# A change to a kernel

A Trainium2 kernel in raw Bass. Each change is traced through the code before it is run; then its result is given, and at the end why.

## The inputs

From the reference program:

~~~python
D_MODEL = 1024
BATCH = 1
SEQ = 256
DEPTH = 1
HEAD_DIM = 64
DIL_PAIRS = ((128, 1), (512, 4), (2048, 16))
DIL_HEADS_PER_GROUP = 4
DIL_HEADS = DIL_HEADS_PER_GROUP * len(DIL_PAIRS)
DIL_WIDTH = DIL_HEADS * HEAD_DIM
DIL_OUT_WIDTH = DIL_HEADS_PER_GROUP * HEAD_DIM
SWA_WINDOW = 128
SWA_Q_HEADS = 8
SWA_KV_HEADS = 2
SWA_Q_WIDTH = SWA_Q_HEADS * HEAD_DIM
SWA_KV_WIDTH = SWA_KV_HEADS * HEAD_DIM
ROPE_THETA = 500000.0
ROPE_DIM = HEAD_DIM // 4
D_FF = 4 * D_MODEL
BLOCK = 128
EPS = 1e-6
NEG = -1e30
IN_SIZES = (DIL_WIDTH, DIL_WIDTH, DIL_WIDTH, SWA_Q_WIDTH, SWA_KV_WIDTH, SWA_KV_WIDTH, D_MODEL, D_MODEL)
IN_WIDTH = sum(IN_SIZES)
DEPTH_2 = 2
MIX_WIDTH = D_MODEL
DIFF_WIDTH = MIX_WIDTH // 2
DIFF_HEADS = DIFF_WIDTH // (2 * HEAD_DIM)
SWA_WIDTH = MIX_WIDTH - DIFF_WIDTH
SWA_Q_HEADS_2 = SWA_WIDTH // HEAD_DIM
SWA_GROUP = SWA_Q_HEADS_2 // SWA_KV_HEADS
WINDOW = 128
D_FF_2 = ((8 * D_MODEL // 3 + 127) // 128) * 128
ROPE_THETA_2 = 10000.0
LN_EPS = 1e-5
def setup_inputs(seed=0):
    out = dict(first_inputs(seed))
    for name, value in second_inputs(seed + 1).items():
        if name != "x":
            out[name + "_2"] = value
    return out
def setup_inputs(seed=0):
    import zlib
    import numpy as np
    out = dict(_drawn_inputs(seed))
    spreads = {}
    factors = {'ln1_g': 8.0,
     'q_norm_a': 8.0,
     'k_norm_a': 8.0,
     'q_norm_b': 8.0,
     'k_norm_b': 8.0,
     'sinks': 64.0,
     'ln2_g': 9.488,
     'diff_lambda_2': 2.891,
     'diff_subln_g_2': 8.0,
     'swa_sink_2': 64.0}
    for name, (base, spread) in spreads.items():
        noise = np.random.default_rng([zlib.crc32(name.encode()), seed]).standard_normal(out[name].shape)
        drawn = base * np.exp(spread * noise) if base else spread * noise
        out[name] = __import__('jax').numpy.asarray(drawn.astype(out[name].dtype))
    for name, factor in factors.items():
        out[name] = (out[name] * factor).astype(out[name].dtype)
    return out
~~~

## The kernel

This version passes the check below. Parts that the changes do not touch are left out, as marked.

~~~python
import math
from contextlib import ExitStack
import numpy as np
import concourse.bass as bass
from concourse import mybir
P = 128
TOK = 256
TT = TOK // P
DM = 1024
KD = DM // P
HD = 64
N1 = 5120
# ... lines 13 to 15 left out
OA_W = DIL_SLOTS * HD
# ... lines 17 to 19 left out
FF2 = 2816
LAYERS = 2
KV = 2
# ... lines 23 to 35 left out
BW = 512
# ... lines 37 to 46 left out
NORMS = ((24, 0), (24, 0), (10, QB1), (10, QB1))
MLP_S = FF1 // BW
FFN_H = BW // 2
FFN_S = FF2 // FFN_H
P_SQ, P_SKV, P_DQ, P_DK, P_DV, P_ALL = 0, 2, 3, 5, 7, 9
U_BRANCH = 2 * S1
U_WOUT1 = U_BRANCH + 3
U_MLP = U_WOUT1 + 4
# ... lines 55 to 58 left out
L_UNITS = L_FFN2 + 3 * FFN_S
U_ALL = U_LAYER + LAYERS * L_UNITS
UNITS = 16
XT1 = 4
QK1_TILES, QK2_TILES = 17, 13
# ... lines 64 to 69 stand in the diff
TURN_DQ, TURN_DK, VALUES_0, VALUES_1, FIRST_OUT, HEADS_0 = 3, 7, 10, 14, 15, 21
ATT_HI = {0: 6, 2: 7, 4: 8, 6: 9, 9: 10, 12: 11, 15: 12, 17: 13, 19: 14}
ATT_LO = {0: (6, 0), 1: (6, 1), 2: (7, 0), 3: (7, 1), 4: (8, 0), 5: (8, 1), 8: (9, 0), 9: (9, 1), 11: (10, 0), 12: (10, 1),
          16: (11, 0), 17: (11, 1), 18: (12, 0), 19: (12, 1), 20: (13, 0), 21: (13, 1), 24: (14, 0)}
ATT_ROPES = {0: (P_DQ, 0), 2: (P_DQ, 1), 4: (P_DK, 0), 6: (P_DK, 1)}
def mlp_up(s):
# ... lines 76 to 81 stand in the diff
    return 3 * s + 4 if s < FFN_S - 1 else 3 * s + 2
FIRST_RING, RING = (0, 1, 2, 3, 4), (2, 3, 5, 6, 0, 1)
SLOT_OF = [FIRST_RING[u % 5] if u < U_MLP else RING[(u - U_MLP) % 6] for u in range(U_ALL)]
def earlier(u):
    return max((v for v in range(u) if SLOT_OF[v] == SLOT_OF[u]), default=None)
# ... lines 87 to 96 left out
AX = mybir.AxisListType
def build(nc, x, positions, ln1_g, w_in, q_norm_a, k_norm_a, q_norm_b, k_norm_b, sinks, w_branch_a,
# ... lines 99 to 106 left out
    w_up_r = w_up[0].rearrange("(k p) n -> p k n", p=P)
# ... lines 108 to 115 left out
    with ctx:
        def sb(name, shape, dt=F32, at=None):
            if at is None:
                return ctx.enter_context(nc.sbuf_tensor(name, shape, dt))
            return nc.alloc_sbuf_tensor_at(name, shape, dt, offset=at)
        def sem(name):
            return ctx.enter_context(nc.semaphore(name))
        KB = 1024
        little_at = 16512
        at_xres = 229312 - 194 * KB
        at_xt, at_ht, at_spare = at_xres + 8 * KB, at_xres + 24 * KB, at_xres + 32 * KB
# ... lines 127 to 129 left out
        at_tail = at_att + 45 * KB
        hi_at = [at_ring + 16 * KB * j for j in range(4)] + [at_ht, at_gates, at_tail]
        raw_at = [a + 8 * KB for a in hi_at]
        assert raw_at[4] == at_spare and at_tail + 16 * KB <= at_att + 62 * KB
        raw = [sb(f"raw{j}", [P, UB], at=a) for j, a in enumerate(raw_at)]
# ... lines 135 to 142 stand in the diff
        ln_b = sb("ln_b", [P, DM], at=at_ln + 4 * KB)
        rope = sb("rope", [P, 4, 8 * ROPE2], at=at_rope)
        gates = sb("gates", [P, TT, 2 * DM], at=at_gates)
        proj1 = sb("proj1", [P, TT, QKV1], at=at_att)
        qkt1 = sb("qkt1", [P, QK1_TILES, TOK], at=at_att + 24 * KB)
        ebuf1 = [sb(f"ebuf1_{j}", [P, 3 * TOK], at=at_att + (41 + 3 * j) * KB) for j in range(3)]
        ptb1 = [sb(f"ptb1_{j}", [P, 3 * TOK], at=at_att + (50 + 3 * j) * KB) for j in range(2)]
        square1 = sb("square1", [P, 2 * DIL_W], at=at_att + 56 * KB)
        oat_hi = sb("oat_hi", [P, TT, TOK], F32R, at=at_att + 56 * KB)
        oat_lo = sb("oat_lo", [P, TT, TOK], F32R, at=at_att + 58 * KB)
        normed = sb("normed", [P, TT, DM], at=at_att)
        squares = sb("squares", [P, TT, DM], at=at_att)
# ... lines 155 to 160 stand in the diff
        ptb2 = [sb(f"ptb2_{j}", [P, 2 * TOK], at=at_att + (38 + 2 * j) * KB) for j in range(2)]
        maps = sb("maps", [P, HALF, TOK], at=at_ln)
        cos2 = sb("cos2", [P, 2, TT, HD], at=at_att + 42 * KB)
        sin2 = sb("sin2", [P, 2, TT, HD], at=at_att + 43 * KB)
        ot_hi = sb("ot_hi", [P, KD, TOK], F32R, at=at_ht)
# ... lines 166 to 174 left out
        ident = little("ident", [P, P])
# ... lines 176 to 198 left out
        scratch = little("scratch", [P, 1])
# ... lines 200 to 216 left out
        ps = ctx.enter_context(nc.psum_tensor("ps", [P, 8, BW], F32))
# ... lines 218 to 226 left out
        lo_done = sem("lo_done")
        used = sem("used")
# ... lines 229 to 269 left out
        hid_act = sem("hid_act")
        hid_ready = sem("hid_ready")
        hid_tr = sem("hid_tr")
        branch_tile0 = sem("branch_tile0")
        ht_hi_done = sem("ht_hi_done")
        ht_lo_done = sem("ht_lo_done")
        res_ready = sem("res_ready")
        mean_ready = sem("mean_ready")
        var_ready = sem("var_ready")
# ... lines 279 to 284 stand in the diff
                sp.wait_ge(used, EARLIER[u] + 1)
            sp.dma_start(dst, src).then_inc(loaded[SLOT_OF[u]], 32)
        def rows_of(u, k=4):
            return raw[SLOT_OF[u]][:, :].rearrange("p (k n) -> p k n", k=k)
        def load_strip(sp, u, w, col):
            for j in range(2):
# ... lines 291 to 297 stand in the diff
                for c in range(2):
                    sp.dma_start(rows_of(u + j)[:, :, c * FFN_H:(c + 1) * FFN_H],
                                 w[:, 4 * j:4 * j + 4, c * FF2 + s * FFN_H:c * FF2 + (s + 1) * FFN_H]
                                 ).then_inc(loaded[SLOT_OF[u + j]], 16)
        def load_window_rows(sp, u, l, col):
            if EARLIER[u] is not None:
                sp.wait_ge(used, EARLIER[u] + 1)
            for r in range(KV):
                row = BW + r * 4 * HD
                sp.dma_start(rows_of(u)[r * HD:(r + 1) * HD, :, :],
                             w_out_2[l, row:row + 4 * HD, col:col + BW].rearrange("(g d) n -> d g n", d=HD)
                             ).then_inc(loaded[SLOT_OF[u]], 16)
# ... lines 310 to 328 left out
        def _(sp):
            sp.dma_start(xres[:, 0, :], x_r[:, 0, :]).then_inc(x_loaded[0], 16)
            sp.dma_start(g_rows[:, :], ln1_g[0, :].rearrange("(k p) -> k p", p=P)).then_inc(g_rows_loaded, 16)
            for u in range(2):
                sp.dma_start(rows_of(u)[:, 0:2, :], w_in_r[:, 4 * u:4 * u + 2, 0:BW]).then_inc(half_loaded[u], 16)
                sp.dma_start(rows_of(u)[:, 2:4, :], w_in_r[:, 4 * u + 2:4 * u + 4, 0:BW]).then_inc(loaded[SLOT_OF[u]], 32)
# ... lines 335 to 339 left out
                load_rows(sp, U_BRANCH + 1 + j, wb_r[:, 2 * j:2 * j + 2, :])
            for s in range(2):
                load_strip(sp, U_WOUT1 + 2 * s, w_out_r, s * BW)
            sp.dma_start(ln_g[:, :], ln2_g[0, :].partition_broadcast(P)).then_inc(g_loaded, 16)
# ... lines 344 to 350 stand in the diff
            for j in range(2):
                load_rows(sp, mlp_down(MLP_S - 1) + j, w_down_r[MLP_S - 1, :, 2 * j:2 * j + 2, :])
            for l in range(LAYERS):
# ... lines 354 to 365 left out
            for t in range(TT):
                for h in range(2):
                    cols = slice(h * BW, (h + 1) * BW)
                    sp.wait_ge(xt_src, 4 * (XT1 + XT1 * LAYERS) + 2 * t + h + 1)
                    sp.dma_start(out_r[:, t, cols], xres[:, t, cols]).then_inc(stored, 16)
            sp.wait_ge(stored, 32 * TT)
        def scaled_hi(act, u, blocks):
            j = SLOT_OF[u]
            for b in blocks:
                cols, k = slice(b * BW, (b + 1) * BW), 4 * (u % 2) + b
                m = act.activation(whi[j][:, cols], raw[j][:, cols], ACT.Copy, scale=g_cols[:, k:k + 1])
            return m
        def scaled_lo(dve, u, blocks):
            j = SLOT_OF[u]
            for b in blocks:
                cols, k = slice(b * BW, (b + 1) * BW), 4 * (u % 2) + b
# ... lines 382 to 384 left out
        def half_split_hi(act, u, h):
            act.wait_ge(half_loaded[u] if h == 0 else loaded[SLOT_OF[u]], 16 if h == 0 else 32)
            scaled_hi(act, u, (2 * h, 2 * h + 1)).then_inc(half_hi if h == 0 else hi_done, 1)
        def half_split_lo(dve, u, h):
            dve.wait_ge(half_hi if h == 0 else hi_done, u + 1)
            scaled_lo(dve, u, (2 * h, 2 * h + 1)).then_inc(half_lo if h == 0 else lo_done, 1)
        def split_hi(act, u):
            j = SLOT_OF[u]
            act.wait_ge(loaded[j], 32 * TURN[u])
            if u < U_BRANCH:
                scaled_hi(act, u, range(4)).then_inc(hi_done, 1)
                return
            act.activation(whi[j][:, :], raw[j][:, :], ACT.Copy).then_inc(hi_done, 1)
        def split_lo(dve, u):
            j = SLOT_OF[u]
            dve.wait_ge(hi_done, u + 1)
            if u < U_BRANCH:
                scaled_lo(dve, u, range(4)).then_inc(lo_done, 1)
                return
            dve.tensor_tensor(wlo[j][:, :], raw[j][:, :], whi[j][:, :].bitcast(F32), ALU.subtract).then_inc(lo_done, 1)
        def split_lo_half(dve, u, h):
            j, part = SLOT_OF[u], slice(h * UB // 2, (h + 1) * UB // 2)
            dve.wait_ge(hi_done, u + 1)
            if u < U_BRANCH:
                m = scaled_lo(dve, u, (2 * h, 2 * h + 1))
            else:
                m = dve.tensor_tensor(wlo[j][:, part], raw[j][:, part], whi[j][:, part].bitcast(F32), ALU.subtract)
            if h == 1:
                m.then_inc(lo_done, 1)
# ... lines 414 to 510 left out
        def read_strip(act, done, parts, banks, func, scale):
            act.wait_ge(used, done)
            for t in range(TT):
                for col, width, dst in parts:
                    src, d = ps[:, banks[t], col:col + width], dst(t)
                    if len(d.shape) == 3:
                        src = src.rearrange("p (g d) -> p g d", d=HD)
# ... lines 518 to 594 left out
        def layer_exps(act, l, f):
            act.wait_ge(top_ready, UNITS * (l + 1) + f + 1)
            i, e = f % 4, ebuf2[f % 3]
            for r in range(KV):
                if f < HALF:
                    n, src = TOK + 1, e[:, r, 0:TOK + 1]
                else:
                    n, src = TOK, layer_set(f)[:, r, 0:TOK]
                m = act.activation(e[:, r, 0:n], src, ACT.Exp, bias=ntop[:, i, r:r + 1], accum_out=den[:, i, r:r + 1])
            m.then_inc(e_ready, 1)
        def layer_read_pt(act, l, f):
# ... lines 606 to 608 left out
            else:
                act.activation(maps[:, f - HALF, :], ps[:, 6, 0:TOK], ACT.Copy).then_inc(pt_out, 1)
# ... lines 611 to 624 left out
        def layer_read_qk(act, l, e, bank, tile, m):
            act.wait_ge(qk_tr, QK1_BANKS + QK2_BANKS * l + e + 1)
            act.activation(qkt2[:, tile:tile + m, :], ps[:, bank, 0:m * TOK].rearrange("p (k n) -> p k n", k=m),
                           ACT.Copy).then_inc(qk_out, 1)
        def read_window_v(act, l, t):
            act.wait_ge(rope_read, 8 * l + 3 + t)
            act.activation(proj2[:, t, SV2:SV2 + KV * HD], ps[:, 6 + t, KV * HD:2 * KV * HD], ACT.Copy).then_inc(v_read, 1)
        def read_diff_v(act, l, u, t):
            if t == 0:
                act.wait_ge(dv_tile, l + 1)
            else:
                act.wait_ge(used, u + L_PROJ + P_ALL)
            act.activation(proj2[:, t, DV2:DV2 + BW], ps[:, t, :], ACT.Copy).then_inc(v_read, 1)
        def heads_act(act, n, t):
            act.wait_ge(xt_tr, 4 * n + 2 * t + 2)
            act.activation(ot_hi[:, 0:4, t * P:(t + 1) * P], ps[:, 2 + t, :].rearrange("p (k n) -> p k n", k=4),
                           ACT.Copy).then_inc(xt_hi_done, 2)
        def head_square(act, i):
            heads, col = NORMS[i]
            if i > 0:
                act.wait_ge(head_ss, i)
            act.drain()
            act.activation(square1[:, 0:heads * HD], proj1[:, i % 2, col:col + heads * HD], ACT.Square).then_inc(head_sq, 1)
        def rms_act(act, i, toks=range(TT)):
            for t in toks:
                if i > 0:
                    act.wait_ge(res_ready, t + 1)
                act.activation(normed[:, t, :], xres[:, t, :], ACT.Square,
                               accum_out=mv[:, t, 1:2]).then_inc(rms_sum, 1)
        def norm_act(act, q, t):
# ... lines 655 to 697 stand in the diff
            act.wait_ge(g_ready, 1)
            half_split_hi(act, 0, 0)
            xt_act(act, 0, toks=(0,), halves=(1,))
            half_split_hi(act, 0, 1)
# ... lines 702 to 746 left out
            xt_act(act, 2, toks=(1,))
            split_hi(act, U_WOUT1 + 3)
            split_hi(act, mlp_up(0))
            rms_act(act, 1, (0,))
            split_hi(act, mlp_up(0) + 1)
# ... lines 752 to 771 stand in the diff
            for l in range(LAYERS):
                u, g, n = U_LAYER + L_UNITS * l, MLP_S + 2 * FFN_S * l, XT1 * (l + 1)
                ffn_act(act, u, g, 2 * l, (u + L_PROJ, u + L_PROJ + 1))
                norm_act(act, 3 * l, 0)
# ... lines 776 to 822 left out
        def branch_b_dve(dve, t):
            tok = slice(t * P, (t + 1) * P)
# ... lines 825 to 827 left out
        def xt_dve(dve, n, tiles=KD, toks=range(TT), banks=XT_BANKS, halves=range(2)):
            for t in toks:
                for b in halves:
                    m = min(4, tiles - 4 * b)
                    ks, tok = slice(4 * b, 4 * b + m), slice(t * P, (t + 1) * P)
# ... lines 833 to 866 left out
        def read_out(dve, u):
            dve.wait_ge(o_ready, u + 1)
            o, (h, qt) = ps[:, 6, :], unit1(u)
            if u < HALF:
                cols = [h * HD]
            else:
                cols = [OA_W + (4 * r + h) * HD for r in range(KV)]
# ... lines 874 to 877 left out
        def rotate_out(dve, l, part, t, bank, ready):
            heads = 2 if part == P_SKV else 8
            col = {P_SQ: SQ2, P_SKV: SK2, P_DQ: 0, P_DK: DK2}[part]
# ... lines 881 to 899 left out
        def rope_tables2(dve):
            for j, scale in enumerate((SCALE, 1.0)):
                for h in range(2):
                    cols = slice(h * ROPE2, (h + 1) * ROPE2)
# ... lines 904 to 937 left out
        def layer_out_dve(dve, l, f):
            dve.wait_ge(o_act, UNITS * l + f + 1)
            g, t = window_unit(f)
            tok = slice(t * P, (t + 1) * P)
            dve.tensor_tensor(ot_lo[:, 4 + g, tok], ps[:, 7, 0:P], ot_hi[:, 4 + g, tok].bitcast(F32),
                              ALU.subtract).then_inc(o_out, 1)
        def sub_norm(dve, l, f):
# ... lines 945 to 948 left out
            if h == 3:
                dve.drain().then_inc(xt_src, 2)
        def heads_dve(dve, n, t):
            tok = slice(t * P, (t + 1) * P)
            dve.wait_ge(xt_hi_done, 4 * n + 2 * t + 2)
            dve.tensor_tensor(ot_lo[:, 0:4, tok], ps[:, 2 + t, :].rearrange("p (k n) -> p k n", k=4),
                              ot_hi[:, 0:4, tok].bitcast(F32), ALU.subtract).then_inc(xt_lo_done, 2)
        def sum_squares(dve, i):
            heads = NORMS[i][0]
            dve.wait_ge(head_sq, i + 1)
            dve.tensor_reduce(ssum[:, 0:heads], square1[:, 0:heads * HD].rearrange("p (h d) -> p h d", d=HD),
                              AX.X, ALU.add).then_inc(head_ss, 1)
        def norm_heads(dve, i):
            heads, col = NORMS[i]
# ... lines 963 to 966 left out
            dve.drain()
# ... lines 968 to 973 left out
            dve.drain()
# ... lines 975 to 979 left out
        def rms_dve(dve, i, toks=range(TT)):
            dve.wait_ge(g_loaded, 16)
            for t in toks:
                dve.wait_ge(rms_rstd, 2 * i + t + 1)
                for h in range(2):
# ... lines 985 to 1024 stand in the diff
                if t == h == 1:
                    dve.wait_ge(used, u + 1)
                elif t == 1 and not ffn:
                    dve.wait_ge(used, u)
                else:
                    dve.wait_ge(y_done, y + 2 * t + h + 1)
                dve.scalar_tensor_tensor(xs, src, (0.5 if ffn else 1.0) / ALPHA, xs, ALU.mult, ALU.add,
                                         accum_out=sums[:, t, h:h + 1])
            def mean(t):
                dve.drain()
                dve.tensor_scalar(nmean[:, t:t + 1], sums[:, t, 0:1], sums[:, t, 1:2], -1.0 / DM,
                                  ALU.add, ALU.mult).then_inc(mean_ready, 1)
                dve.drain()
            def centre(t):
                dve.scalar_tensor_tensor(cent[:, t, :], xres[:, t, :], nmean[:, t:t + 1], ln_g[:, :], ALU.add, ALU.mult)
            def scale(t):
                dve.drain()
                dve.wait_ge(lrs_ready, 2 * q + t + 1)
                for h in range(2):
                    cols = slice(h * BW, (h + 1) * BW)
                    dve.scalar_tensor_tensor(xres[:, t, cols], cent[:, t, cols], lrs[:, t:t + 1], ln_b[:, cols],
                                             ALU.mult, ALU.add).then_inc(xt_src, 1)
# ... lines 1047 to 1062 left out
        def angles(dve):
# ... lines 1064 to 1066 left out
            dve.drain()
# ... lines 1068 to 1104 left out
        def _(dve):
# ... lines 1106 to 1150 left out
            dve.drain().then_inc(xt_src, 8)
            dve.wait_ge(gate_half, S1 - S1_GATES)
            dve.wait_ge(used, U_BRANCH + 1)
# ... lines 1154 to 1158 left out
            for t in range(TT):
                if t == 0:
                    dve.wait_ge(branch_tile0, 1)
                else:
                    split_lo(dve, U_WOUT1 + 1)
                    xt_dve(dve, 2, toks=(0,))
                    dve.wait_ge(used, U_BRANCH + 3)
                dve.tensor_tensor(mix_b[:, t, :], ps[:, 4 + 2 * t:6 + 2 * t, :].rearrange("p b n -> p (b n)"),
                                  gates[:, t, DM:2 * DM], ALU.mult)
                dve.drain()
                dve.tensor_tensor(mixed[:, t, :], mixed[:, t, :], mix_b[:, t, :], ALU.add).then_inc(xt_src, 2)
# ... lines 1170 to 1172 left out
            def add_branches(t, h, done):
                cols = slice(h * BW, (h + 1) * BW)
                if done is not None:
                    dve.wait_ge(*done)
# ... lines 1177 to 1180 left out
            add_branches(0, 1, (y_done, 1)).then_inc(res_ready, 1)
            rms_dve(dve, 1, (0,))
            split_lo(dve, mlp_up(0) + 1)
            add_branches(1, 1, (used, U_WOUT1 + 4)).then_inc(res_ready, 1)
            xt_dve(dve, 3, toks=(0,))
# ... lines 1186 to 1205 stand in the diff
                for h in range(2):
                    cols = slice(h * BW, (h + 1) * BW)
                    if t == h == 1:
                        dve.wait_ge(used, U_LAYER)
                    else:
                        dve.wait_ge(y_done, 1 + 2 * t + h + 1)
                    dve.tensor_tensor(xres[:, t, cols], xres[:, t, cols], ps[:, 4 + 2 * t + h, :],
                                      ALU.add).then_inc(xt_src, 1)
# ... lines 1214 to 1251 left out
        def tile_mm(pe, hi, lo, k, u, b, t, bank, start, stop, width=BW):
            o, tok = ps[:, bank, 0:width], slice(t * P, (t + 1) * P)
            pe.matmul(o, hi[:, k, tok], block_of(whi, u, b, width), start=start, stop=False)
            pe.matmul(o, hi[:, k, tok], block_of(wlo, u, b, width), start=False, stop=False)
            return pe.matmul(o, lo[:, k, tok], block_of(whi, u, b, width), start=False, stop=stop)
# ... lines 1257 to 1272 left out
        def xt_half_pe(pe, n, t, b, src, tiles=KD, banks=XT_BANKS):
# ... lines 1274 to 1280 left out
        def first_tile(pe, n, u, t, bank, before_last=None):
            o, tok = ps[:, bank, :], slice(t * P, (t + 1) * P)
# ... lines 1283 to 1298 left out
        def pairs_of_first_tile(pe, q, what):
            o, tok, u = ps[:, 0, :], slice(0, P), q // 2
# ... lines 1301 to 1328 left out
        def first_strip(pe, n, src, u, turned=1, banks=XT_BANKS, tile=None):
# ... lines 1330 to 1509 left out
        def strip_piece(pe, l, u, p):
# ... lines 1511 to 1518 left out
            if t == 0 and k % 4 == 0:
                pe.wait_ge(lo_done, v + k // 4 + 1)
            m = tile_mm(pe, xt_hi, xt_lo, k, v + k // 4, k % 4, t, t, k == 0, k == KD - 1)
            if t == 1 and k % 4 == 3:
                m.then_inc(used, 1)
            if t == 0 and k == KD - 1:
                m.then_inc(dv_tile if part == 2 else rope_tile, 1)
        def wout_piece(pe, l, v, h, k0, t, k, start):
# ... lines 1527 to 1532 left out
            if t == k == 0:
                pe.wait_ge(lo_done, v + 1)
            m = tile_mm(pe, ot_hi, ot_lo, k0 + k, v, k, t, 4 * h + t, start and k == 0, not start and k == 3)
            if t == 1 and k == 3:
                m.then_inc(used, 1)
            return m
        def heads_pe(pe, n, t, l):
            pe.wait_ge(xt_src, 4 * n + 2 * t + 2)
            pe.wait_ge(e_ready, UNITS * (l + 2) - 1)
# ... lines 1542 to 1572 stand in the diff
                        for t in range(TT):
                            m = down_tile(pe, u, k, h, t, first and i == k == 0, False, 2 * i + k, par)
                m.then_inc(used, 1)
        def ffn_pe(pe, u, g, f, n, late=None, banks=XT_BANKS):
# ... lines 1577 to 1599 stand in the diff
            for t in range(TT):
# ... lines 1601 to 1618 stand in the diff
            for _ in range(12):
                pe.transpose(ps[:, 3, 0:P], ident[:, :], ident[:, :])
            pe.wait_ge(g_rows_loaded, 16)
            pe.transpose(ps[:, 0, 0:KD], g_rows[:, :], ident[0:KD, 0:KD]).then_inc(g_turned, 1)
# ... lines 1623 to 1665 left out
            for t in range(TT):
                pe.wait_ge(xt_lo_done, 6 + 2 * t)
                for j in range(2):
                    u = U_BRANCH + 1 + j
                    if t == 0:
                        pe.wait_ge(lo_done, u + 1)
# ... lines 1672 to 1677 left out
                    if t == 1:
                        m.then_inc(used, 1)
                    if t == 1 and j == 0:
                        for b in range(2):
                            xt_half_pe(pe, 2, 0, b, mixed)
                if t == 0:
                    m.then_inc(branch_tile0, 1)
            first_strip(pe, 2, mixed, U_WOUT1, 2)
# ... lines 1686 to 1699 stand in the diff
                            xt_half_pe(pe, XT1, 0, 0, xres)
                        m = down_tile(pe, mlp_down(e) + k // 2, k % 2, h, t, False, k == 3, k, e % 2)
                        if t == h == 1 and k % 2 == 1:
                            m.then_inc(used, 1)
                    if t == 0 or h == 0:
                        m.then_inc(y_done, 1)
            for l in range(LAYERS):
# ... lines 1707 to 1710 left out
                pe.wait_ge(lo_done, v + 1)
                for t in range(TT):
                    for k in range(KD):
                        m = tile_mm(pe, xt_hi, xt_lo, k, v, k, t, 6 + t, k == 0, k == KD - 1, 2 * KV * HD)
                    m.then_inc(rope_tile if t == 0 else used, 1)
# ... lines 1716 to 1775 left out
~~~

## The check

Each version is built for the chip and then run in the instruction-level simulator with its race detector on. The run must end, and the outputs must be finite and agree with the reference within bounds. A version can fail by a data race, a semaphore race, a deadlock, NaN or inf, wrong values, a read of memory that it has not written, or a refusal by the build. The simulator fills memory that was never written with NaN and refuses most reads of bytes that still belong to an earlier tile.

## Change 1, to the kernel above

~~~diff
--- before.py
+++ after.py
@@ -64,6 +64,8 @@
 QK1_BANKS, QK2_BANKS = 9, 7
 HALF = UNITS // 2
 XT_BANKS, XT_BANKS_MIX = (4, 5, 6, 7), (6, 7, 2, 3)
+UP_BANKS = (2, 0)
+HID_BANKS = (4, 5)
 SET_TURNS = ("sq", "sk", 0, 1, 2, 3, "dq", 4, 5, 6, 7, "dk", 8, 9, 10, 11, 12, 13, 14, 15)
 FILL_BEFORE, FILL = 8, (4,) * 6 + (2,) * 9 + (1, 1) + (2,) * 6
 STEPS = len(FILL)
@@ -76,6 +78,12 @@
     return U_MLP + (4 * s - 2 if s else 0)
 def mlp_down(s):
     return U_MLP + (4 * s + 4 if s < MLP_S - 1 else 4 * s + 2)
+def up_index(g):
+    return g - 1 if g < MLP_S else g - 2 - (g - MLP_S) // FFN_S
+def hid_acts(g):
+    return 2 * g if g < 2 else 2 * (g - MLP_S + 1)
+def hid_turns(g):
+    return 0 if g == 0 else 2 * (1 + (g - MLP_S) // FFN_S)
 def ffn_up(s):
     return 3 * s - 1 if s else 0
 def ffn_down(s):
@@ -135,8 +143,8 @@
         wlo = [sb(f"wlo{j}", [P, UB], F32R, at=a) for j, a in enumerate(raw_at)]
         whi = [sb(f"whi{j}", [P, UB], F32R, at=a) for j, a in enumerate(hi_at)]
         xres = sb("xres", [P, TT, DM], at=at_xres)
-        xt_hi = sb("xt_hi", [P, KD, TOK], F32R, at=at_xt)
-        xt_lo = sb("xt_lo", [P, KD, TOK], F32R, at=at_xt + 8 * KB)
+        xt_both = sb("xt_both", [P, 2, KD, TOK], F32R, at=at_xt)
+        xt_hi, xt_lo = xt_both[:, 0], xt_both[:, 1]
         ht_hi = [sb(f"ht_hi{j}", [P, BW // P, TOK], F32R, at=a) for j, a in enumerate((at_ht, at_spare))]
         ht_lo = [sb(f"ht_lo{j}", [P, BW // P, TOK], F32R, at=a + 4 * KB) for j, a in enumerate((at_ht, at_spare))]
         ln_g = sb("ln_g", [P, DM], at=at_ln)
@@ -155,6 +163,8 @@
         cent = sb("cent", [P, TT, DM], at=at_att + 16 * KB)
         hid_a = sb("hid_a", [P, TT, BW], at=at_att + 8 * KB)
         hid_b = sb("hid_b", [P, TT, BW], at=at_att + 12 * KB)
+        hidden4 = hid_b[:, :, :].rearrange("p j (k n) -> p (j k) n", n=TOK)
+        hidden2 = hidden4[:, 2:4, :]
         proj2 = sb("proj2", [P, TT, N2], at=at_att)
         qkt2 = sb("qkt2", [P, QK2_TILES, TOK], at=at_att + 18 * KB)
         ebuf2 = [sb(f"ebuf2_{j}", [P, 2, TOK + 8], at=at_att + 31 * KB + 2112 * j) for j in range(3)]
@@ -279,6 +289,7 @@
         lrs_ready = sem("lrs_ready")
         stored = sem("stored")
         up_tile = sem("up_tile")
+        up_read = sem("up_read")
         y_done = sem("y_done")
         def load(sp, u, dst, src):
             if EARLIER[u] is not None:
@@ -291,7 +302,13 @@
                 load(sp, u + j, rows_of(u + j), w[:, 4 * j:4 * j + 4, col:col + BW])
         def load_rows(sp, u, src):
             load(sp, u, rows_of(u, 2), src)
+        def load_columns(sp, u, w, col):
+            load(sp, u, rows_of(u, KD), w[:, :, col:col + BW // 2])
         def load_ffn_in(sp, u, w, s):
+            if s > 0:
+                for c in range(2):
+                    load_columns(sp, u + c, w, c * FF2 + s * FFN_H)
+                return
             for j in range(2):
                 if EARLIER[u + j] is not None:
                     sp.wait_ge(used, EARLIER[u + j] + 1)
@@ -344,7 +361,11 @@
             for s in range(MLP_S):
                 if s == 1:
                     sp.wait_ge(xt_src, 12)
-                load_strip(sp, mlp_up(s), w_up_r, s * BW)
+                if s == 0:
+                    load_strip(sp, mlp_up(s), w_up_r, s * BW)
+                else:
+                    for j in range(2):
+                        load_columns(sp, mlp_up(s) + j, w_up_r, s * BW + j * BW // 2)
                 if s > 0:
                     for j in range(2):
                         load_rows(sp, mlp_down(s - 1) + j, w_down_r[s - 1, :, 2 * j:2 * j + 2, :])
@@ -655,43 +676,45 @@
             act.wait_ge(mean_ready, 2 * q + t + 1)
             act.activation(squares[:, t, :], xres[:, t, :], ACT.Square, bias=nmean[:, t:t + 1],
                            accum_out=mv[:, t, 1:2]).then_inc(var_ready, 1)
-        def hidden_act(act, g, u, par, ffn, early=None, toks=range(TT)):
+        def hidden_act(act, g, u, ffn):
             w = FFN_H if ffn else BW
-            for t in toks:
-                if early is not None and t == 0:
-                    act.wait_ge(up_tile, early)
-                else:
-                    act.wait_ge(used, u + 1)
-                act.activation(hid_a[:, t, 0:w], ps[:, 2 * par + t, 0:w], ACT.Silu if ffn else ACT.Relu).then_inc(hid_act, 1)
-        def ht_act(act, g, par, ffn, toks=range(TT)):
+            for t in range(TT):
+                act.wait_ge(used, u + 1)
+                act.activation(hid_a[:, t, 0:w], ps[:, t, 0:w], ACT.Silu if ffn else ACT.Relu).then_inc(hid_act, 1)
+        def ht_act(act, g, ffn):
             k = (FFN_H if ffn else BW) // P
-            for t in toks:
-                act.wait_ge(hid_tr, 2 * g + t + 1)
-                act.activation(ht_hi[par][:, 0:k, t * P:(t + 1) * P], ps[:, 2 * par + t, 0:k * P].rearrange("p (k n) -> p k n", k=k),
+            for t in range(TT):
+                act.wait_ge(hid_tr, hid_turns(g) + t + 1)
+                act.activation(ht_hi[0][:, 0:k, t * P:(t + 1) * P],
+                               ps[:, HID_BANKS[t], 0:k * P].rearrange("p (k n) -> p k n", k=k),
                                ACT.Copy).then_inc(ht_hi_done, 1)
+        def gate_act(act, g):
+            act.wait_ge(up_read, 2 * up_index(g) + 1)
+            act.activation(hid_b[:, 0, :], hid_a[:, 0, :], ACT.Silu).then_inc(hid_act, 2)
         def ffn_act(act, u, g, f, after):
-            def chunk(s):
-                hidden_act(act, g + s, u + ffn_up(s) + 1, s % 2, True)
+            for j in range(2):
+                split_hi(act, u + ffn_up(1) + j)
+            act.activation(scratch[:, :], ident[:, 0:1], ACT.Silu)
+            hidden_act(act, g, u + ffn_up(0) + 1, True)
+            split_hi(act, u + ffn_down(0))
+            ht_act(act, g, True)
+            for s in range(1, FFN_S - 1):
+                split_hi(act, u + ffn_up(s + 1))
+                gate_act(act, g + s)
+                split_hi(act, u + ffn_up(s + 1) + 1)
                 split_hi(act, u + ffn_down(s))
-                ht_act(act, g + s, s % 2, True)
-            for s in range(FFN_S - 1):
-                if s > 0:
-                    chunk(s - 1)
-                for j in range(2):
-                    split_hi(act, u + ffn_up(s + 1) + j)
-                if s == 0:
-                    act.activation(scratch[:, :], ident[:, 0:1], ACT.Silu)
-            chunk(FFN_S - 2)
+                act.wait_ge(hid_ready, 2 * (g + s) + 2)
+                act.activation(ht_hi[s % 2][:, 0:2, :], hidden2, ACT.Copy).then_inc(ht_hi_done, 2)
             e = FFN_S - 1
             split_hi(act, u + ffn_down(e))
+            gate_act(act, g + e)
             for v in after[:1]:
                 split_hi(act, v)
-            hidden_act(act, g + e, u + ffn_up(e) + 1, e % 2, True, f + 1, (0,))
+            for k in range(2):
+                act.wait_ge(hid_ready, 2 * (g + e) + k + 1)
+                act.activation(ht_hi[e % 2][:, k, :], hidden2[:, k, :], ACT.Copy).then_inc(ht_hi_done, 1)
             for v in after[1:]:
                 split_hi(act, v)
-            ht_act(act, g + e, e % 2, True, (0,))
-            hidden_act(act, g + e, u + ffn_up(e) + 1, e % 2, True, f + 1, (1,))
-            ht_act(act, g + e, e % 2, True, (1,))
         @block.scalar
         def _(act):
             xt_act(act, 0, toks=(0,), halves=(0,))
@@ -752,20 +775,21 @@
             xt_act(act, 3, toks=(0,))
             rms_act(act, 1, (1,))
             xt_act(act, 3, toks=(1,))
-            for s in range(MLP_S):
-                if s > 0:
-                    hidden_act(act, s - 1, mlp_up(s - 1) + 1, 1 - s % 2, False)
-                    split_hi(act, mlp_down(s - 1))
-                    ht_act(act, s - 1, 1 - s % 2, False)
-                    split_hi(act, mlp_down(s - 1) + 1)
-                if s < MLP_S - 1:
-                    for j in range(2):
+            for j in range(2):
+                split_hi(act, mlp_up(1) + j)
+            hidden_act(act, 0, mlp_up(0) + 1, False)
+            split_hi(act, mlp_down(0))
+            ht_act(act, 0, False)
+            split_hi(act, mlp_down(0) + 1)
+            for s in range(1, MLP_S):
+                for j in range(2):
+                    if s < MLP_S - 1:
                         split_hi(act, mlp_up(s + 1) + j)
-            e = MLP_S - 1
-            hidden_act(act, e, mlp_up(e) + 1, e % 2, False)
-            split_hi(act, mlp_down(e))
-            ht_act(act, e, e % 2, False)
-            split_hi(act, mlp_down(e) + 1)
+                    act.wait_ge(hid_ready, 2 * s + j + 1)
+                    act.activation(ht_hi[s % 2][:, 2 * j:2 * j + 2, :], hidden4[:, 2 * j:2 * j + 2, :],
+                                   ACT.Copy).then_inc(ht_hi_done, 1)
+                for j in range(2):
+                    split_hi(act, mlp_down(s) + j)
             for j in range(2):
                 split_hi(act, U_LAYER + j)
             xt_act(act, XT1)
@@ -985,40 +1009,69 @@
                     cols = slice(h * BW, (h + 1) * BW)
                     dve.scalar_tensor_tensor(normed[:, t, cols], xres[:, t, cols], lrs[:, t:t + 1], ln_g[:, cols],
                                              ALU.mult, ALU.mult).then_inc(xt_src, 1)
-        def hidden_dve(dve, g, par, ffn, toks=range(TT)):
+        def hidden_dve(dve, g, ffn):
             w = FFN_H if ffn else BW
-            for t in toks:
-                dve.wait_ge(hid_act, 2 * g + t + 1)
-                other = ps[:, 2 * par + t, w:2 * w] if ffn else hid_a[:, t, 0:w]
+            for t in range(TT):
+                dve.wait_ge(hid_act, hid_acts(g) + t + 1)
+                other = ps[:, t, w:2 * w] if ffn else hid_a[:, t, 0:w]
                 dve.tensor_tensor(hid_b[:, t, 0:w], hid_a[:, t, 0:w], other, ALU.mult).then_inc(hid_ready, 1)
-        def ht_dve(dve, g, par, ffn, toks=range(TT)):
+        def ht_dve(dve, g, ffn):
             k = (FFN_H if ffn else BW) // P
-            for t in toks:
+            for t in range(TT):
                 tok = slice(t * P, (t + 1) * P)
                 dve.wait_ge(ht_hi_done, 2 * g + t + 1)
-                dve.tensor_tensor(ht_lo[par][:, 0:k, tok], ps[:, 2 * par + t, 0:k * P].rearrange("p (k n) -> p k n", k=k),
-                                  ht_hi[par][:, 0:k, tok].bitcast(F32), ALU.subtract).then_inc(ht_lo_done, 1)
+                dve.tensor_tensor(ht_lo[0][:, 0:k, tok], ps[:, HID_BANKS[t], 0:k * P].rearrange("p (k n) -> p k n", k=k),
+                                  ht_hi[0][:, 0:k, tok].bitcast(F32), ALU.subtract).then_inc(ht_lo_done, 1)
+        def up_sum(dve, j, k, n):
+            b = UP_BANKS[j] + k
+            return dve.tensor_reduce(hid_a[:, j, k * TOK:(k + n) * TOK].rearrange("p (k n) -> p k n", k=n),
+                                     ps[:, b:b + n, :].rearrange("p k (j n) -> p k n j", j=2), AX.X, ALU.add)
+        def ht_rest(dve, g, par, k, n, src, done, by):
+            dve.wait_ge(ht_hi_done, 2 * g + done)
+            dve.tensor_tensor(ht_lo[par][:, k:k + n, :], src, ht_hi[par][:, k:k + n, :].bitcast(F32),
+                              ALU.subtract).then_inc(ht_lo_done, by)
         def ffn_dve(dve, u, g, after):
-            def chunk(s):
-                hidden_dve(dve, g + s, s % 2, True)
+            for j in range(2):
+                split_lo(dve, u + ffn_up(1) + j)
+            hidden_dve(dve, g, True)
+            split_lo(dve, u + ffn_down(0))
+            ht_dve(dve, g, True)
+            for s in range(1, FFN_S - 1):
+                split_lo(dve, u + ffn_up(s + 1))
+                dve.wait_ge(used, u + ffn_up(s) + 1)
+                up_sum(dve, 0, 0, 2).then_inc(up_read, 1)
+                split_lo(dve, u + ffn_up(s + 1) + 1)
+                dve.wait_ge(used, u + ffn_up(s) + 2)
+                up_sum(dve, 1, 0, 2).then_inc(up_read, 1)
+                dve.drain()
+                dve.wait_ge(hid_act, hid_acts(g + s) + 2)
+                dve.tensor_tensor(hid_b[:, 1, :], hid_a[:, 1, :], hid_b[:, 0, :], ALU.mult).then_inc(hid_ready, 2)
                 split_lo(dve, u + ffn_down(s))
-                ht_dve(dve, g + s, s % 2, True)
-            for s in range(FFN_S - 1):
-                if s > 0:
-                    chunk(s - 1)
-                for j in range(2):
-                    split_lo(dve, u + ffn_up(s + 1) + j)
-            chunk(FFN_S - 2)
+                ht_rest(dve, g + s, s % 2, 0, 2, hidden2, 2, 2)
             e = FFN_S - 1
+            dve.wait_ge(used, u + ffn_up(e) + 1)
+            up_sum(dve, 0, 0, 2).then_inc(up_read, 1)
             split_lo(dve, u + ffn_down(e))
+            for k in range(2):
+                cols = slice(k * TOK, (k + 1) * TOK)
+                if k == 0:
+                    dve.wait_ge(up_tile, g // FFN_S + 1)
+                else:
+                    dve.wait_ge(used, u + ffn_up(e) + 2)
+                m = up_sum(dve, 1, k, 1)
+                if k == 1:
+                    m.then_inc(up_read, 1)
+                dve.drain()
+                dve.wait_ge(hid_act, hid_acts(g + e) + 2)
+                dve.tensor_tensor(hid_b[:, 1, cols], hid_a[:, 1, cols], hid_b[:, 0, cols], ALU.mult).then_inc(hid_ready, 1)
+                if k == 1:
+                    for v in after[:1]:
+                        split_lo_half(dve, v, 0)
+                ht_rest(dve, g + e, e % 2, k, 1, hidden2[:, k:k + 1, :], k + 1, 1)
             for v in after[:1]:
-                split_lo(dve, v)
-            hidden_dve(dve, g + e, e % 2, True, (0,))
+                split_lo_half(dve, v, 1)
             for v in after[1:]:
                 split_lo(dve, v)
-            ht_dve(dve, g + e, e % 2, True, (0,))
-            hidden_dve(dve, g + e, e % 2, True, (1,))
-            ht_dve(dve, g + e, e % 2, True, (1,))
         def norm_dve(dve, q, n, y, u, ffn, last=False):
             def add(t, h):
                 xs, src = xres[:, t, h * BW:(h + 1) * BW], ps[:, 4 + 2 * t + h if ffn else 4 * h + t, :]
@@ -1186,20 +1239,27 @@
             rms_dve(dve, 1, (1,))
             xt_dve(dve, 3, toks=(1,))
             rope_tables2(dve)
-            for s in range(MLP_S):
-                if s > 0:
-                    hidden_dve(dve, s - 1, 1 - s % 2, False)
-                    split_lo(dve, mlp_down(s - 1))
-                    ht_dve(dve, s - 1, 1 - s % 2, False)
-                    split_lo(dve, mlp_down(s - 1) + 1)
-                if s < MLP_S - 1:
-                    for j in range(2):
+            for j in range(2):
+                split_lo(dve, mlp_up(1) + j)
+            hidden_dve(dve, 0, False)
+            split_lo(dve, mlp_down(0))
+            ht_dve(dve, 0, False)
+            split_lo(dve, mlp_down(0) + 1)
+            for s in range(1, MLP_S):
+                for j in range(2):
+                    if s < MLP_S - 1:
                         split_lo(dve, mlp_up(s + 1) + j)
-            e = MLP_S - 1
-            hidden_dve(dve, e, e % 2, False)
-            split_lo(dve, mlp_down(e))
-            ht_dve(dve, e, e % 2, False)
-            split_lo(dve, mlp_down(e) + 1)
+                    dve.wait_ge(used, mlp_up(s) + j + 1)
+                    up_sum(dve, j, 0, 2).then_inc(up_read, 1)
+                    dve.drain()
+                    dve.scalar_tensor_tensor(hid_b[:, j, :], hid_a[:, j, :], 0.0, hid_a[:, j, :],
+                                             ALU.max, ALU.mult).then_inc(hid_ready, 1)
+                    if j == 1:
+                        split_lo(dve, mlp_down(s))
+                    if j == 1 or s == MLP_S - 1:
+                        for i in range(j + 1) if s < MLP_S - 1 else (j,):
+                            ht_rest(dve, s, s % 2, 2 * i, 2, hidden4[:, 2 * i:2 * i + 2, :], i + 1, 1)
+                split_lo(dve, mlp_down(s) + 1)
             for j in range(2):
                 split_lo(dve, U_LAYER + j)
             for t in range(TT):
@@ -1542,31 +1602,37 @@
             for k in range(4):
                 m = pe.transpose(ps[:, 2 + t, k * P:(k + 1) * P], proj2[:, t, k * P:(k + 1) * P], ident[:, :])
             m.then_inc(xt_tr, 2)
-        def hid_tile_pe(pe, g, par, t, ffn):
+        def hid_tile_pe(pe, g, t, ffn):
             pe.wait_ge(hid_ready, 2 * g + t + 1)
             for k in range((FFN_H if ffn else BW) // P):
-                m = pe.transpose(ps[:, 2 * par + t, k * P:(k + 1) * P], hid_b[:, t, k * P:(k + 1) * P], ident[:, :])
+                m = pe.transpose(ps[:, HID_BANKS[t], k * P:(k + 1) * P], hid_b[:, t, k * P:(k + 1) * P], ident[:, :])
             m.then_inc(hid_tr, 1)
-        def hid_tr_pe(pe, g, par, ffn):
-            for t in range(TT):
-                hid_tile_pe(pe, g, par, t, ffn)
-        def up_chunk(pe, u, par, between=None, at=None):
-            for k in range(KD):
-                if k % 4 == 0:
-                    pe.wait_ge(lo_done, u + k // 4 + 1)
-                for t in range(TT):
-                    m = tile_mm(pe, xt_hi, xt_lo, k, u + k // 4, k % 4, t, 2 * par + t, k == 0, k == KD - 1)
-                if k % 4 == 3:
-                    m.then_inc(used, 1)
-                if k == at:
-                    between()
+        def up_unit(pe, u, j, k):
+            o = ps[:, UP_BANKS[j] + k, :]
+            pe.wait_ge(lo_done, u + 1)
+            for b in range(KD):
+                cols = slice(b * BW // 2 + k * P, b * BW // 2 + (k + 1) * P)
+                pe.matmul(o.rearrange("p (j n) -> p j n", j=2), whi[SLOT_OF[u]][:, cols], xt_both[:, :, b, :],
+                          start=b == 0, stop=False)
+                m = pe.matmul(o[:, 0:TOK], wlo[SLOT_OF[u]][:, cols], xt_hi[:, b, :], start=False, stop=b == KD - 1)
+            return m
+        def up_chunk(pe, u, g, first=None, tile=False):
+            for j in range(2):
+                for k in range(2):
+                    if first is not None and j == 1:
+                        hid_tile_pe(pe, g - 1, k, first)
+                    elif k == 0 and up_index(g) > 0:
+                        pe.wait_ge(up_read, 2 * up_index(g) - 1 + j)
+                    m = up_unit(pe, u + j, j, k)
+                    if k == 1:
+                        m.then_inc(used, 1)
+                    elif tile and j == 1:
+                        m.then_inc(up_tile, 1)
         def down_tile(pe, u, k, h, t, first, last, kh, par):
             return tile_mm(pe, ht_hi[par], ht_lo[par], kh, u, 2 * k + h, t, 4 + 2 * t + h, first, last)
-        def down(pe, units, g, par, first=False, between=None):
+        def down(pe, units, g, par, first=False):
             pe.wait_ge(ht_lo_done, 2 * g + 2)
             for i, u in enumerate(units):
-                if i == 1 and between is not None:
-                    between()
                 pe.wait_ge(lo_done, u + 1)
                 for k in range(2):
                     for h in range(2):
@@ -1577,23 +1643,10 @@
             e = FFN_S - 1
             first_strip(pe, n, xres, u, banks=banks)
             for s in range(1, e):
-                up_chunk(pe, u + ffn_up(s), s % 2, lambda: hid_tr_pe(pe, g + s - 1, 1 - s % 2, True), 5 if s == 1 else 1)
+                up_chunk(pe, u + ffn_up(s), g + s, True if s == 1 else None)
                 down(pe, (u + ffn_down(s - 1),), g + s - 1, 1 - s % 2, s == 1)
-            v, par = u + ffn_up(e), e % 2
-            pe.wait_ge(lo_done, v + 1)
-            for k in range(4):
-                for t in range(TT):
-                    m = tile_mm(pe, xt_hi, xt_lo, k, v, k, t, 2 * par + t, k == 0, False)
-                if k == 1:
-                    hid_tr_pe(pe, g + e - 1, 1 - par, True)
-            m.then_inc(used, 1)
-            pe.wait_ge(lo_done, v + 2)
-            for t in range(TT):
-                for k in range(4, KD):
-                    m = tile_mm(pe, xt_hi, xt_lo, k, v + 1, k - 4, t, 2 * par + t, False, k == KD - 1)
-                    if t == 1 and k == 6:
-                        hid_tile_pe(pe, g + e, par, 0, True)
-                m.then_inc(up_tile if t == 0 else used, 1)
+            par = e % 2
+            up_chunk(pe, u + ffn_up(e), g + e, tile=True)
             before, end = u + ffn_down(e - 1), u + ffn_down(e)
             pe.wait_ge(lo_done, before + 1)
             pe.wait_ge(ht_lo_done, 2 * (g + e - 1) + 2)
@@ -1601,18 +1654,22 @@
                 for k in range(2):
                     for h in range(2):
                         m = down_tile(pe, before, k, h, t, False, False, k, 1 - par)
-                if t == 0:
-                    hid_tile_pe(pe, g + e, par, 1, True)
-                    pe.wait_ge(lo_done, end + 1)
-                else:
+                if t == 1:
                     m.then_inc(used, 1)
-                pe.wait_ge(ht_lo_done, 2 * (g + e) + t + 1)
-                for h in range(2):
-                    for k in range(2):
-                        if t == h == k == 1 and late is not None:
-                            late()
+                    for h in range(2):
+                        for k in range(2):
+                            if h == k == 1 and late is not None:
+                                late()
+                            m = down_tile(pe, end, k, h, t, False, k == 1, k, par)
+                        m.then_inc(used if h == 1 else y_done, 1)
+                    continue
+                pe.wait_ge(lo_done, end + 1)
+                for k in range(2):
+                    pe.wait_ge(ht_lo_done, 2 * (g + e) + k + 1)
+                    for h in range(2):
                         m = down_tile(pe, end, k, h, t, False, k == 1, k, par)
-                    m.then_inc(used if t == h == 1 else y_done, 1)
+                        if k == 1:
+                            m.then_inc(y_done, 1)
         @block.tensor
         def _(pe):
             pe.wait_ge(ident_ready, 1)
@@ -1686,14 +1743,13 @@
             tiles_strip(pe, U_WOUT1 + 2, 2, lambda: xt_half_pe(pe, 3, 0, 0, normed))
             first_strip(pe, 3, normed, mlp_up(0))
             for s in range(1, MLP_S):
-                up_chunk(pe, mlp_up(s), s % 2, lambda: hid_tr_pe(pe, s - 1, 1 - s % 2, False), 2)
-                down(pe, (mlp_down(s - 1), mlp_down(s - 1) + 1), s - 1, 1 - s % 2, s == 1,
-                     (lambda: hid_tr_pe(pe, s, s % 2, False)) if s == MLP_S - 1 else None)
+                up_chunk(pe, mlp_up(s), s, False if s == 1 else None)
+                down(pe, (mlp_down(s - 1), mlp_down(s - 1) + 1), s - 1, 1 - s % 2, s == 1)
             e = MLP_S - 1
             for j in range(2):
                 pe.wait_ge(lo_done, mlp_down(e) + j + 1)
             for t in range(TT):
-                pe.wait_ge(ht_lo_done, 2 * e + t + 1)
+                pe.wait_ge(ht_lo_done, 2 * e + 2)
                 for h in range(2):
                     for k in range(4):
                         if t == h == 1 and k == 3:
~~~

### Trace

1. Hunks in order.
 - Constants `UP_BANKS=(2,0)` and `HID_BANKS=(4,5)`; index helpers `up_index`, `hid_acts`, `hid_turns`.
 - `xt_hi`/`xt_lo` become views of one `xt_both` [P,2,8,256]; `hidden4`/`hidden2` are views of `hid_b`.
 - New semaphore `up_read`; `load_columns` replaces row loads for chunks s>0, in the MLP and the FFN.
 - ACT: `hidden_act`/`ht_act` now serve chunk 0 only; `gate_act` and direct copies of `hid_b` to `ht_hi` serve the rest.
 - DVE: `up_sum`, `ht_rest`, new `ffn_dve` and MLP loops.
 - PE: `up_unit`/`up_chunk` compute the up product already transposed; the tail of `ffn_pe` and the last MLP wait change.

2. Layout of `xt_both`. One half is 8·256·4 = 8 KiB, so `xt_both[:, 1]` begins at `at_xt + 8 KB`, as the old `xt_lo` did. Writers through the views put bytes where `xt_both[:, :, b, :]` reads them. Total space is unchanged.

3. Weight layout. `rows_of(u, KD)` is [P,8,256]; `load_columns` fills block b with contraction rows of block b and 256 columns. `up_unit` takes `cols` from b·256+k·128, 128 wide. The output is [128 features, 2×256], exactly one 2 KiB bank. Tile 2j+k holds features s·512+j·256+k·128; `down_tile` uses `kh = 2*i+k`, matching. In the FFN, unit 0 is the gate half and unit 1 the `FF2` half, which agrees with silu on `hid_a[:,0]`. `load` adds 32 per unit, equal to the two 16s of the row form.

4. Is the accumulation sound when `wlo` writes only `o[:, 0:TOK]`? The b=0 matmul has `start` over all 512 columns, setting their bits; later ones add. The matmul with `stop` addresses only the left half; the Trainium skill's PSUM page says `last_mm` has no observable effect on hardware. `up_sum` then adds both halves: hi·hi, lo(w)·hi and hi·lo(x). The reduced view is [P,n,256,2] and the output [P,n,256], fp32 with one PSUM input. Legal and right.

5. Counters, taking `MLP_S` = 8 (4·1024/512; `FF1` itself is left out) and `FFN_S` = 11. `up_index`: MLP 1..7 gives 0..6; FFN g=9 gives 7, g=18 gives 16, next block g=20 gives 20−2−1 = 17. Consecutive. `hid_acts`: 0, then 2 for g=8 and 4 for g=9; MLP chunk 0 adds 2 and each FFN chunk adds 2. `hid_turns(8)` = 2, `hid_turns(19)` = 4, matching two turns per chunk 0. `up_tile` waits for g//11+1: g = 8, 19, 30, 41 give 1, 2, 3, 4. `hid_ready`, `ht_hi_done` and `ht_lo_done` still gain 2 per chunk. Each is raised by one engine.

6. Up-bank reuse. Chunk 1, j=0 goes to banks 2,3; j=1 to banks 0,1, which held chunk 0. Can j=1,k=0 overwrite bank 0 before it is read? `hid_tile_pe(pe, g - 1, k, first)` first waits for `hid_ready` 2(g−1)+k+1, raised by DVE after ACT read bank k, and after DVE's own read in the FFN. Closed per bank. Later chunks wait for `up_read` 2·index−1+j: chunk 2 waits for 1, then 2, exactly the previous reads of j=0 and j=1. FFN chunk 1 after the MLP waits for 13, j=0 of MLP chunk 7. In chunk e, `up_sum(dve, 1, k, 1)` reads bank 0 after `up_tile` while PE fills bank 1; those are different banks.

7. Banks 4,5 take chunk 0's transposes. Where banks 4,5 held the xt transposes, their reads are waited for before chunk 0's last matmuls, and the first `down` waits for `ht_lo_done` 2g+2, after both ACT and DVE have read the turned data. No collision is found.

8. `hid_a`/`hid_b` reuse. At s=1 DVE writes `hid_b[:,0]` after only the j=0 `used`, while the PE transposes sit in j=1. Could the transposes still be reading it? `ht_dve` stands before it and waits for `ht_hi_done`, which ACT raises after both `hid_tr` counts. Closed. In the FFN, `gate_act` of s=1 follows `ht_act` likewise. For a middle trip s=5, `gate_act` rewrites `hid_b[:,0]` after ACT waited for the previous `hid_ready`, past DVE's product; DVE rewrites `hid_a[:,0]` after waiting for the previous `hid_act`, and `hid_b[:,1]` after the previous `ht_hi_done`.

9. DVE reads after its own writes. `up_sum` to the product has `dve.drain()`; product to `ht_rest` passes through `hid_ready`, ACT's copy and `ht_hi_done`. ACT's read of `hid_a[:,0]` waits for `up_read`. The skill's VectorE page warns that back-to-back dependent operations can read stale data, and these fences meet that.

10. `ht_hi[s%2]` and `ht_lo[s%2]` are rewritten after `used` of up(s). PE issued down(s−2) before up(s), and the skill's TensorE page says matmuls complete in program order. Closed.

11. Unit order and waiting cycles. FFN units: up(1)=2,3, down(0)=4, up(2)=5,6, down(1)=7; at the end up(10)=29,30, down(9)=31, down(10)=32. ACT, DVE and PE take them in that order. With six ring slots, unit 3s+2 reuses 3s−4, up(s−1); unit 3s+4 reuses 3s−2, down(s−2), which PE finishes before up(s). Unit 33 reuses 27, and 34 reuses 28 = down(8), before up(10). DVE's second `split_lo` needs ACT past `gate_act`, which needs only the `up_read` just raised. ACT splits down(s) before waiting for `hid_ready`, so DVE's `split_lo` follows. In the MLP, ACT and DVE alternate similarly through s=7, where `ht_rest` runs per j. `split_lo_half` raises `lo_done` once, at h=1. No cycle.

12. FFN tail. At t=0, k is outer, and `y_done` rises for h=0 then h=1 at k=1; at t=1, h=0 raises `y_done` and h=1 raises `used`. `before` raises `used` ahead of `end`. `norm_dve`'s waits match, and `late` stays before the last tile.

13. Weighing: the riskiest new access is PE rewriting banks 0,1 in `up_chunk`, closed by `hid_ready` for the first chunk and `up_read` thereafter. The half-bank `stop` and the unseen callers leave some doubt, but no printed line shows a fault. The forecast is a pass.

Verdict before the run: it passes the check (chance of passing: 83 in 100).

### Result

The version passed the check.

## Why change 1 passed

A near version read memory that it had not written, or went out of bounds:

~~~text
RuntimeError: Attempt to read data for sbuf tensor xt_both_73 (id: 30) accessed memory that's potentially conflicting with
  - xt_hi_71 (line 128, 
~~~

From that version to this one:

~~~diff
--- before.py
+++ after.py
@@ -144,7 +144,6 @@
         whi = [sb(f"whi{j}", [P, UB], F32R, at=a) for j, a in enumerate(hi_at)]
         xres = sb("xres", [P, TT, DM], at=at_xres)
-        xt_hi = sb("xt_hi", [P, KD, TOK], F32R, at=at_xt)
-        xt_lo = sb("xt_lo", [P, KD, TOK], F32R, at=at_xt + 8 * KB)
         xt_both = sb("xt_both", [P, 2, KD, TOK], F32R, at=at_xt)
+        xt_hi, xt_lo = xt_both[:, 0], xt_both[:, 1]
         ht_hi = [sb(f"ht_hi{j}", [P, BW // P, TOK], F32R, at=a) for j, a in enumerate((at_ht, at_spare))]
         ht_lo = [sb(f"ht_lo{j}", [P, BW // P, TOK], F32R, at=a + 4 * KB) for j, a in enumerate((at_ht, at_spare))]
~~~

The easiest place to break was the new moving operand `xt_both[:, :, b, :]` in `up_unit`, which reads the hi and lo halves of the turned input as one access. Other code still fills those bytes under the names `xt_hi` and `xt_lo`. The line that keeps it right is `xt_hi, xt_lo = xt_both[:, 0], xt_both[:, 1]`: the two names are views of one tensor, so every write through them is a write to `xt_both`.

The near version instead allocated three tensors: `xt_hi` at `at_xt`, `xt_lo` at `at_xt + 8 * KB`, and `xt_both` again at `at_xt`. The addresses are identical, since one half is 8·256·4 = 8192 bytes. Its run stopped with "Attempt to read data for sbuf tensor xt_both_73", in conflict with `xt_hi_71`: the bytes belonged to the tensor that had been written, and `xt_both` itself was never written. The reading instruction is not named; likely it is the first matmul of `up_unit`.

The deciding rule, that bytes are read under the tensor that owns them, comes from the check's text and this message. The later reuse of PSUM banks 0 and 1 is held by `hid_ready` in `hid_tile_pe` and then by `up_read`.

On a chip. No chip run of this version is shown, and a pass in the simulator leaves that open.

The trace in hindsight. The forecast was right. Step 2 decided the near version's point: it says "Writers through the views put bytes where `xt_both[:, :, b, :]` reads them", though it argued from offsets and did not state that ownership goes by tensor. Step 13 ranked the PSUM banks as riskiest instead; step 6 closes that access with `hid_ready` for chunk 1 and then with the `up_read` waits 2·index−1+j, recounted as 1 and 2 for chunk 2.

The recounted indices hold: `up_index` 7, 16, 17 for g = 9, 18, 20, and `up_tile` 1 to 4. Step 5's `MLP_S` = 8 rested on the left-out `FF1`; steps 7 and 12 touched left-out callers. The pass settles, for the simulator only, the doubts about the half-bank `stop` and those callers.

To carry over. When a change adds a wider operand over bytes that other code fills under older names, check that the older names are views of the same tensor, not separate tensors allocated at the same address.
